# Two-layer trunk: spatial gating, SwiGLU, gated linear attention, SwiGLU, final norm

A Trainium2 kernel in raw Bass, and a series of changes to it. Each change is traced through the code, then its result is given.

Most weights arrive as a stream of units of two 128-row tiles by 512 columns, which the sync queue loads into a four-slot ring `raw`. For each unit the Scalar engine copies a float32r upper part into `w_hi`, the Vector engine subtracts it to leave `w_lo`, and the Tensor engine multiplies the parts in three passes. Product sets alternate between the two halves of the eight PSUM banks, and the Scalar and Vector engines drain one set while the next is multiplied. Counting semaphores order the engines: `landed`, `hi_ready`, `lo_ready` and `units_used` for the ring, `banks_free` and `turned` for PSUM, and one semaphore per hand-over of activations. GpSimd loads most of the constants and sums the squares for the norms, and `arena` is reused by successive phases.

## The inputs

The reference program's inputs, by name, type and shape:

~~~text
x: float32 [1, 512, 1024]
mix_norm: float32 [2, 1024]
a_w_in: float32 [1, 1024, 6144]
a_ln_g: float32 [1, 3072]
a_ln_b: float32 [1, 3072]
a_w_s: float32 [1, 8, 128, 128]
a_b_s: float32 [1, 8, 128]
a_w_out: float32 [1, 3072, 1024]
b_w_in: float32 [1, 1024, 3088]
b_w_g2: float32 [1, 16, 512]
b_b_g: float32 [1, 512]
b_gn_g: float32 [1, 4, 256]
b_w_out: float32 [1, 1024, 1024]
ffn_norm: float32 [2, 1024]
ffn_w_gate: float32 [2, 1024, 2816]
ffn_w_up: float32 [2, 1024, 2816]
ffn_w_down: float32 [2, 2816, 1024]
final_norm: float32 [1024]
~~~

## The kernel

This version passes the check below. Parts that the changes do not touch are left out, as marked.

~~~python
from contextlib import ExitStack, contextmanager
import concourse.bass as bass
from concourse import mybir
ALU = mybir.AluOpType
ACT = mybir.ActivationFunctionType
F32 = mybir.dt.float32
F32R = mybir.dt.float32r
U8 = mybir.dt.uint8
P = 128
T = 512
NW = T // P
D = 1024
ND = D // P
CH = 64
SGW = 3 * D
NG = 8
NC_SG = SGW // P
CT_G = NC_SG // NG
NH = 4
DV = D // NH
DK = D // 2 // NH
RANK = 16
TAU = 16.0
HID = 2816
EPS = 1e-6
UK = 2
UC = 512
RING = 4
LEAD = 7
GROUP = 8
LAST = HID // P - 2 * GROUP
NU = ND // UK
LEVELS = [64, 32, 16, 8, 4, 2, 1]
DIAG = len(LEVELS)
MIX0, FFN0, MIX1, FFN1, FINAL = range(5)
GAIN, LN_G, LN_B, GATE_B, GN_G, N_VEC = 0, 40, 64, 88, 92, 100
UNITS = (6 * NU
# ... lines 38 to 40 left out
SETS = []
# ... lines 42 to 46 left out
def _swiglu_sets(f):
    for s in range(11):
        SETS.append((f"{f}g{s}", NU))
        if s in (3, 7):
            SETS.extend([(f"{f}o{s}0", NU), (f"{f}o{s}1", NU)])
    SETS.extend([(f"{f}oz0", LAST // UK), (f"{f}oz1", LAST // UK)])
# ... lines 53 to 58 left out
ROWSUMS = 1
INDEX = {name: n + ROWSUMS for n, (name, _) in enumerate(SETS)}
def bank(name):
    return 4 * (INDEX[name] % 2)
def units_through(name):
    return sum(n for _, n in SETS[:INDEX[name] - ROWSUMS + 1])
def turned_through(name):
    return ROWSUMS + sum(n == 0 for _, n in SETS[:INDEX[name] - ROWSUMS + 1])
class Count:
    def __init__(self, n=0):
        self.n, self.i, self.per = n, None, 0
    def add(self, k=1):
        self.n += k
        return self.value()
    def value(self, more=0):
        return self.n + more if self.i is None else self.i * self.per + (self.n + more)
@contextmanager
def turns(eng, times, *counts):
    before = [c.n for c, _ in counts]
    with eng.Fori(0, times) as i:
        for c, per in counts:
            c.i, c.per = i, per
        yield i
    for (c, per), n in zip(counts, before):
        assert c.n == n + per, "a count grew by another amount than stated"
        c.i, c.n = None, n + per * times
def build_trunk(nc, x_T, weights, spatial_T, spatial_bias, vectors, w_g2, level_masks, identity, out_T):
    with ExitStack() as ctx:
        top = [(nc.sbuf_base + 31) // 32 * 32]
        def place(name, shape, dt=F32, over=None):
            at = top[0] if over is None else over
            words = 1
            for s in shape[1:]:
                words *= s
            if over is None:
                top[0] = at + (words * (1 if dt == U8 else 4) + 31) // 32 * 32
            t = nc.alloc_sbuf_tensor_at(name, shape, dt, offset=at)
            return t, at
        xT, _ = place("xT", [P, ND, T])
        h_hi, _ = place("h_hi", [P, ND, T], F32R)
        h_lo, _ = place("h_lo", [P, ND, T], F32R)
        y_hi, at_yhi = place("y_hi", [P, GROUP, T], F32R)
        y_lo, at_ylo = place("y_lo", [P, GROUP, T], F32R)
        raw, _ = place("raw", [P, RING, UK * UC])
        w_hi, _ = place("w_hi", [P, RING, UK * UC], F32R)
        w_lo, _ = place("w_lo", [P, RING, UK * UC], F32R)
        arena, _ = place("arena", [P, 17 * 1024])
        sumsq, _ = place("sumsq", [P, T])
        square, _ = place("square", [P, T])
        rstd_row, _ = place("rstd_row", [P, T])
        ident, _ = place("ident", [P, P])
        ones, _ = place("ones", [P, P])
        masks, _ = place("masks", [P, DIAG + 1, P], U8)
        vec, _ = place("vec", [P, N_VEC])
        rstd_col, _ = place("rstd_col", [P, NW])
        eps, _ = place("eps", [P, 1])
        stats, _ = place("stats", [P, NW, 6, 6])
        moments, _ = place("moments", [P, NW, 2])
        ln_rstd, _ = place("ln_rstd", [P, NW])
        glast, _ = place("glast", [P, NH, NW])
        state, _ = place("state", [P, NH, NW - 1, DV], over=at_yhi)
        v_gla, _ = place("v_gla", [P, NW, D], over=at_ylo)
        ps = ctx.enter_context(nc.psum_tensor("ps", [P, 8, T], F32))
        def region(at, a, b):
            return arena[:, at * 1024:at * 1024 + a * b].rearrange("p (a b) -> p a b", a=a)
        v_sg = region(0, NW, SGW)
        ws_T = region(12, NG, P)
        ws_rows = region(13, NG, P)
        bias_s = region(14, NG, P)
        pair = region(15, 4, T)
        s_bias = square[:].rearrange("p (j t) -> p j t", j=4)
        q_T = region(0, NH, T)
        k_T = region(2, NH, T)
        G_T = region(4, NH, T)
        QK = [region(6, NH, T), region(8, NH, T)]
        A_T = region(10, NH, T)
        gate_T = [region(12, NH, T), region(2, NH, T)]
        k_nat = region(14, NH, T)
        rstd_o = region(14, NH, T)
        g2_sb = arena[0:RANK, 16 * 1024:16 * 1024 + NH * DK]
        gz_T = arena[0:RANK, 16 * 1024 + T:17 * 1024]
        o_T = [QK[1], QK[0]]
        o_sq = [q_T, G_T]
        result = region(0, ND, T)
        def sem(name):
            return ctx.enter_context(nc.semaphore(name))
        landed = [sem(f"weights_landed_{i}") for i in range(RING)]
        hi_ready = sem("hi_ready")
        lo_ready = sem("lo_ready")
        units_used = sem("units_used")
        turned = sem("turned")
        banks_free = sem("banks_free")
        x_landed = [sem(f"x_landed_{i}") for i in range(2)]
        spatial_landed = sem("spatial_landed")
        vec_landed = sem("vec_landed")
        late_landed = sem("late_landed")
        g2_landed = sem("g2_landed")
        consts_ready = sem("consts_ready")
        x_ready = sem("x_ready")
        hhi_ready = sem("hhi_ready")
# ... lines 159 to 186 left out
        out_stored = sem("out_stored")
        block = ctx.enter_context(nc.Block())
        @block.sync
        def _(sp):
            for half in range(2):
                sp.dma_start(xT[:, 4 * half:4 * half + 4, :], x_T[:, 4 * half:4 * half + 4, :]).then_inc(
                    x_landed[half], 16)
                sp.dma_start(raw[:, half, :], weights[half]).then_inc(landed[half], 16)
            for slot in range(2, RING):
                sp.dma_start(raw[:, slot, :], weights[slot]).then_inc(landed[slot], 16)
            issued = Count(RING)
            with turns(sp, UNITS // RING - 1, (issued, RING)) as i:
                for slot in range(RING):
                    sp.wait_ge(lo_ready, issued.value(1 - RING))
                    sp.dma_start(raw[:, slot, :], weights[bass.ds(i * RING + (RING + slot), 1), :, :].rearrange(
                        "u p c -> p (u c)")).then_inc(landed[slot], 16)
                    issued.add()
            for tile in range(ND):
                sp.wait_ge(out_ready, tile + 1)
                sp.dma_start(out_T[tile * P:(tile + 1) * P, :], result[:, tile, :]).then_inc(out_stored, 16)
            sp.wait_ge(out_stored, 16 * ND)
        @block.gpsimd
        def _(pool):
            pool.dma_start(ws_T[0:CH], spatial_T[0:CH]).then_inc(spatial_landed, 16)
            pool.dma_start(ws_T[CH:P, :, CH:P], spatial_T[CH:P, :, CH:P]).then_inc(spatial_landed, 16)
            pool.dma_start(bias_s, spatial_bias.partition_broadcast(P)).then_inc(late_landed, 16)
            pool.dma_start(masks[:], level_masks).then_inc(late_landed, 16)
            pool.dma_start(ident[:], identity).then_inc(late_landed, 16)
            nc.gpsimd.memset(ones[:], 1.0).then_inc(consts_ready, 1)
            pool.wait_ge(consts_ready, 1)
            nc.gpsimd.memset(eps[:], EPS).then_inc(consts_ready, 1)
            pool.wait_ge(consts_ready, 2)
            nc.gpsimd.memset(ws_T[CH:P, :, 0:CH], 0.0).then_inc(consts_ready, 1)
            pool.wait_ge(consts_ready, 3)
            for n in range(5 * ND):
                pool.wait_ge(sq_ready, n + 1)
                if n % ND == 0:
                    nc.gpsimd.tensor_copy(sumsq[:], square[:]).then_inc(sum_ready, 1)
                else:
                    pool.wait_ge(sum_ready, n)
                    nc.gpsimd.tensor_tensor(sumsq[:], sumsq[:], square[:], ALU.add).then_inc(sum_ready, 1)
        @block.tensor
        def _(pe):
            used = Count()
            sets = Count()
            y_seen = Count()
            norms = Count()
            h_before = Count()
            def open_set():
                b = 4 * (sets.n % 2)
                if sets.i is not None or sets.n >= 2:
                    pe.wait_ge(banks_free, sets.value(-1))
                sets.add()
                return b
            def three_passes(acc, w_h, w_l, o_h, o_l, weights_stationary, start, stop):
                if weights_stationary:
                    nc.tensor.matmul(acc, w_h, o_l, start=start, stop=False)
                    nc.tensor.matmul(acc, w_h, o_h, start=False, stop=False)
                    return nc.tensor.matmul(acc, w_l, o_h, start=False, stop=stop)
                nc.tensor.matmul(acc, o_h, w_l, start=start, stop=False)
                nc.tensor.matmul(acc, o_h, w_h, start=False, stop=False)
                return nc.tensor.matmul(acc, o_l, w_h, start=False, stop=stop)
            def norm_matmuls(b):
                pe.wait_ge(sum_ready, norms.add() * ND)
                nc.tensor.matmul(ps[:, b + 3, :], ones[:], sumsq[:], start=True, stop=True)
                for w in range(NW):
                    m = nc.tensor.matmul(ps[:, b + 2, w:w + 1], sumsq[:, w * P:(w + 1) * P], ones[:, 0:1],
                                         start=True, stop=True)
                m.then_inc(norm_sums, 1)
# ... lines 256 to 283 left out
            def in_set(**kw):
                product_set(h_hi, h_lo, ND, **kw)
            def out_sets(nk):
                for _ in range(2):
                    product_set(y_hi, y_lo, nk, wait_y=True)
                y_seen.add(nk)
            b = open_set()
            pe.wait_ge(spatial_landed, 32)
            pe.wait_ge(consts_ready, 3)
            for n in range(2):
                m = nc.tensor.matmul(ps[:, b + n, :], ones[:], ws_T[:, 4 * n:4 * n + 4, :], start=True, stop=True)
# ... lines 295 to 312 left out
            def swiglu():
                h_before.add(ND)
                in_set(wait_h=True, norm_inside=True)
                in_set(norm_before=True)
                in_set()
                in_set()
                out_sets(GROUP)
                for _ in range(4):
                    in_set()
                out_sets(GROUP)
                for _ in range(3):
                    in_set()
                out_sets(LAST)
# ... lines 326 to 338 left out
            def pairs(lhs, rhs):
                b = 4 * ((sets.n - 1) % 2)
                for h in range(NH):
                    for w in range(NW):
                        c = slice(w * P, (w + 1) * P)
                        m = nc.tensor.matmul(ps[:, b + h, c], lhs[:, h, c], rhs[:, h, c], start=True, stop=True)
                m.then_inc(turned, 1)
            def level(item):
                open_set()
                pe.wait_ge(qk_ready, item + 1)
                pairs(QK[item % 2], QK[item % 2])
# ... lines 350 to 357 left out
            pe.wait_ge(qk_ready, 5)
            pe.wait_ge(late_landed, 48)
            for h in range(NH):
                for w in range(NW - 1):
# ... lines 362 to 395 left out
            def head_sums():
                pe.wait_ge(opair_ready, NH)
                for h in range(NH):
                    m = nc.tensor.matmul(ps[:, o_bank + h, :], ones[:], o_sq[h // 2][:, 2 * (h % 2), :],
                                         start=True, stop=True)
                m.then_inc(turned, 1)
            in_set(inside=head_sums)
            out_sets(ND)
            swiglu()
            b = open_set()
            norm_matmuls(b)
        @block.scalar
        def _(act):
            unit = Count()
            x_seen, pre, y_seen, norms, squares, diffs = (Count() for _ in range(6))
            def split():
                if unit.i is None and unit.n >= UNITS:
                    return
                slot, rounds = unit.n % RING, 16 * (unit.n // RING + 1)
                act.wait_ge(landed[slot], rounds if unit.i is None else unit.i * (16 * unit.per // RING) + rounds)
                if unit.i is not None or unit.n >= RING:
                    act.wait_ge(units_used, unit.value(1 - RING))
                nc.scalar.copy(w_hi[:, slot, :], raw[:, slot, :]).then_inc(hi_ready, 1)
                unit.add()
            def drain(n, piece=None):
                for j in range(4):
                    if j < n - n % 2:
                        split()
                    if piece is not None:
                        piece(j)
                if n % 2:
                    split()
            def drain_before_turned(piece):
                split()
                for j in range(4):
                    piece(j)
            def splits_put_off():
                for _ in range(NU - 1):
                    split()
            def finish_norm(b):
                act.wait_ge(norm_sums, norms.add())
                nc.scalar.activation(rstd_col[:], ps[:, b + 2, 0:NW], ACT.Sqrt, bias=eps[:, 0:1], scale=1.0 / D)
                nc.scalar.activation(rstd_row[:], ps[:, b + 3, :], ACT.Sqrt, bias=eps[:, 0:1],
                                     scale=1.0 / D).then_inc(root_ready, 1)
            def square_tile(tile):
                if squares.n:
                    act.wait_ge(sum_ready, squares.n)
                nc.scalar.activation(square[:], xT[:, tile, :], ACT.Square).then_inc(sq_ready, 1)
                squares.add()
            def operand_tile(tile, gain):
                nc.scalar.activation(h_hi[:, tile, :], xT[:, tile, :], ACT.Copy,
                                     scale=vec[:, GAIN + gain * ND + tile:GAIN + gain * ND + tile + 1]).then_inc(
                                         hhi_ready, 1)
                square_tile(tile)
            def drain_out(n, gain):
                for half in range(2):
                    def piece(j):
                        if gain is None:
                            x_seen.add()
                            return
                        act.wait_ge(x_ready, x_seen.add())
                        if gain == FINAL:
                            square_tile(4 * half + j)
                        else:
                            operand_tile(4 * half + j, gain)
                    drain(n, piece)
            def upper_y(tile, source):
                act.wait_ge(y_ready, y_seen.add())
                nc.scalar.copy(y_hi[:, tile, :], source).then_inc(yhi_ready, 1)
            def function(tile, f):
                act.wait_ge(pre_ready, pre.add())
                nc.scalar.activation(tile, tile, f).then_inc(fn_ready, 1)
            act.dma_start(vec[:], vectors).then_inc(vec_landed, 16)
            act.wait_ge(vec_landed, 16)
            act.wait_ge(consts_ready, 3)
            for tile in range(ND):
                if tile % 4 == 0:
                    act.wait_ge(x_landed[tile // 4], 16)
                operand_tile(tile, MIX0)
                if tile < RING - 1:
                    split()
            for _ in range(LEAD - RING + 1):
                split()
            finish_norm(bank("v1"))
            act.wait_ge(rstd_ready, norms.n)
            with turns(act, 3, (unit, 2 * NU)) as i:
                for s in range(2):
                    b = bank(f"v{s}")
                    def piece(w):
                        nc.scalar.activation(v_sg[:, w, bass.ds(i * (2 * UC) + s * UC, UC)], ps[:, b + w, :],
                                             ACT.Gelu, scale=rstd_col[:, w:w + 1]).then_inc(v_ready, 1)
                    drain(NU, piece)
            act.wait_ge(var_ready, 1)
            nc.scalar.activation(ln_rstd[:], moments[:, :, 1], ACT.Sqrt, bias=eps[:, 0:1]).then_inc(std_ready, 1)
            for g in range(NC_SG // GROUP):
                for s in range(2):
                    drain_before_turned(lambda j: function(pair[:, j, :], ACT.Gelu))
                    for j in range(4):
                        upper_y(4 * s + j, pair[:, j, :])
                    splits_put_off()
                drain_out(GROUP // UK, FFN0 if g == 2 else None)
            def gate_up(tile0):
                for j in range(2):
                    split()
                    function(pair[:, j, :], ACT.Silu)
                split()
                for j in range(2):
                    upper_y(tile0 + j, pair[:, j, :])
                split()
            def swiglu(f, gain):
                finish_norm(bank(f + "g1"))
                gate_up(0)
                with turns(act, 2, (unit, 24), (pre, 8), (y_seen, 8), (x_seen, ND)):
                    for s in range(1, 4):
                        gate_up(2 * s)
                    drain_out(GROUP // UK, None)
                    gate_up(0)
                for s in range(1, 3):
                    gate_up(2 * s)
                drain_out(LAST // UK, gain)
            swiglu("f", MIX1)
            act.wait_ge(ylo_ready, y_seen.n)
            act.dma_start(g2_sb, w_g2).then_inc(g2_landed, 16)
            finish_norm(bank("q"))
            drain(NU)
            split()
            act.wait_ge(banks_free, INDEX["z"] + 1)
            nc.scalar.activation(QK[0], G_T, ACT.Abs).then_inc(act_own, 1)
            act.wait_ge(act_own, 1)
            nc.scalar.activation(QK[0], QK[0], ACT.Exp, scale=-1.0).then_inc(act_own, 1)
            act.wait_ge(act_own, 2)
            nc.scalar.activation(QK[0], QK[0], ACT.Ln, bias=ones[:, 0:1]).then_inc(softplus_ready, 1)
            splits_put_off()
            def exponential():
                buf = QK[diffs.n % 2]
                act.wait_ge(diff_ready, diffs.add())
                nc.scalar.activation(buf, buf, ACT.Exp, scale=1.0 / TAU).then_inc(exp_ready, 1)
            exponential()
# ... lines 534 to 536 left out
            def v_pieces(half):
                name = f"gv{half}"
                def piece(w):
                    if w == 0:
                        act.wait_ge(units_used, units_through(name))
                    nc.scalar.activation(v_gla[:, w, half * UC:(half + 1) * UC], ps[:, bank(name) + w, :], ACT.Copy,
                                         scale=rstd_col[:, w:w + 1]).then_inc(v_ready, 1)
                drain_before_turned(piece)
            v_pieces(0)
            exponential()
            exponential()
            splits_put_off()
            v_pieces(1)
            exponential()
            exponential()
            splits_put_off()
            drain_before_turned(lambda j: function(gate_T[0][:, j, :], ACT.Silu))
            for _ in range(3):
                exponential()
            for t in range(ND):
                act.wait_ge(o_ready, t + 1)
                nc.scalar.activation(o_sq[t // 4][:, t % 4, :], o_T[t // 4][:, t % 4, :], ACT.Square).then_inc(
                    osq_ready, 1)
            act.wait_ge(turned, turned_through("osum"))
            for h in range(NH):
                nc.scalar.activation(rstd_o[:, h, :], ps[:, bank("osum") + h, :], ACT.Sqrt, bias=eps[:, 0:1],
                                     scale=1.0 / DV).then_inc(oroot_ready, 1)
            for t in range(4):
                upper_y(t, o_T[0][:, t, :])
            splits_put_off()
            drain_before_turned(lambda j: function(gate_T[1][:, j, :], ACT.Silu))
            for t in range(4):
                upper_y(4 + t, o_T[1][:, t, :])
            splits_put_off()
            drain_out(NU, FFN1)
            swiglu("F", FINAL)
            finish_norm(bank("end"))
        @block.vector
        def _(dve):
# ... lines 576 to 578 left out
            x_done, h_done, pre, y_done, norms, v_seen, own, products = (Count() for _ in range(8))
            def split():
                if unit.i is None and unit.n >= UNITS:
                    return
                slot = unit.n % RING
                dve.wait_ge(hi_ready, unit.value(1))
                nc.vector.tensor_tensor(w_lo[:, slot, :], raw[:, slot, :], w_hi[:, slot, :].bitcast(F32),
                                        ALU.subtract).then_inc(lo_ready, 1)
                unit.add()
            def product_banks(n):
                b = 4 * (sets.n % 2)
                dve.wait_ge(units_used, drained.add(n))
                sets.add()
                return b
            def turned_banks(name):
                b = 4 * (sets.n % 2)
                assert sets.i is not None or sets.n == INDEX[name]
                dve.wait_ge(turned, turned_through(name))
                sets.add()
                return b
            def after_own(ins):
                ins.then_inc(dve_own, 1)
                dve.wait_ge(dve_own, own.add())
            def finish_norm():
                dve.wait_ge(root_ready, norms.add())
                nc.vector.reciprocal(rstd_col[:], rstd_col[:])
                nc.vector.reciprocal(rstd_row[:], rstd_row[:]).then_inc(rstd_ready, 1)
                dve.wait_ge(rstd_ready, norms.n)
            def lower_h(tile, gain):
                dve.wait_ge(hhi_ready, h_done.add())
                nc.vector.scalar_tensor_tensor(out=h_lo[:, tile, :], in0=xT[:, tile, :],
                                               scalar=vec[:, GAIN + gain * ND + tile:GAIN + gain * ND + tile + 1],
                                               in1=h_hi[:, tile, :].bitcast(F32), op0=ALU.mult,
                                               op1=ALU.subtract).then_inc(hlo_ready, 1)
            def drain_out(n, gain):
                for half in range(2):
                    b = None
                    for j in range(4):
                        if j < n - n % 2:
                            split()
                        if b is None:
                            b = product_banks(n)
                        tile = 4 * half + j
                        nc.vector.tensor_tensor(xT[:, tile, :], ps[:, b + j, :], xT[:, tile, :], ALU.add).then_inc(
                            x_ready, 1)
                        x_done.add()
                        if gain not in (None, FINAL) and j > 0:
                            lower_h(tile - 1, gain)
                    dve.wait_ge(x_ready, x_done.value())
                    dve.sem_inc(banks_free, 1)
                    if gain not in (None, FINAL):
                        lower_h(4 * half + 3, gain)
                    if n % 2:
                        split()
            def lower_y(tile, source):
                dve.wait_ge(yhi_ready, y_done.add())
                nc.vector.tensor_tensor(y_lo[:, tile, :], source, y_hi[:, tile, :].bitcast(F32),
                                        ALU.subtract).then_inc(ylo_ready, 1)
            def splits_put_off():
                for _ in range(NU - 1):
                    split()
            dve.wait_ge(vec_landed, 16)
            dve.wait_ge(x_landed[0], 16)
            for tile in range(ND):
# ... lines 643 to 645 left out
                if tile < RING - 1:
                    split()
            b = 4 * (sets.n % 2)
            dve.wait_ge(turned, 1)
# ... lines 650 to 652 left out
            for _ in range(LEAD - RING + 1):
                split()
            finish_norm()
            with turns(dve, 3, (unit, 2 * NU), (drained, 2 * NU), (sets, 2), (v_seen, 2 * NW)) as i:
                for s in range(2):
                    for w in range(NW):
                        dve.wait_ge(v_ready, v_seen.add())
                        split()
                        nc.vector.bn_stats(stats[:, w, bass.ds(i * 2 + s, 1), :].rearrange("p a s -> p (a s)"),
                                           v_sg[:, w, bass.ds(i * (2 * UC) + s * UC, UC)]).then_inc(stats_ready, 1)
# ... lines 663 to 671 left out
            for w in range(NW):
                nc.vector.tensor_scalar(v_sg[:, w, :], v_sg[:, w, :], moments[:, w, 0:1], ln_rstd[:, w:w + 1],
                                        ALU.subtract, ALU.mult).then_inc(vhat_ready, 1)
            dve.wait_ge(late_landed, 48)
            for g in range(NC_SG // GROUP):
                for s in range(2):
                    split()
                    b = product_banks(NU)
                    if y_done.n:
# ... lines 681 to 706 left out
                    dve.sem_inc(banks_free, 1)
                    splits_put_off()
                drain_out(GROUP // UK, FFN0 if g == 2 else None)
            def gate_up(tile0):
                def scale(j):
                    nc.vector.tensor_tensor(pair[:, 2 + j, :], ps[:, b + 2 + j, :], rstd_row[:], ALU.mult)
                    nc.vector.tensor_tensor(pair[:, j, :], ps[:, b + j, :], rstd_row[:], ALU.mult).then_inc(
                        pre_ready, 1)
                    pre.add()
                def multiply(j):
                    dve.wait_ge(fn_ready, pre.value(j - 1))
                    nc.vector.tensor_tensor(pair[:, j, :], pair[:, j, :], pair[:, 2 + j, :], ALU.mult).then_inc(
                        y_ready, 1)
                split()
                b = product_banks(NU)
                dve.wait_ge(ylo_ready, y_done.value())
                scale(0)
                split()
                scale(1)
                multiply(0)
                split()
                multiply(1)
                dve.sem_inc(banks_free, 1)
                lower_y(tile0, pair[:, 0, :])
                lower_y(tile0 + 1, pair[:, 1, :])
                split()
            def swiglu(gain):
                finish_norm()
                gate_up(0)
                with turns(dve, 2, (unit, 24), (drained, 24), (sets, 6), (pre, 8), (y_done, 8), (x_done, ND)):
                    for s in range(1, 4):
                        gate_up(2 * s)
                    drain_out(GROUP // UK, None)
                    gate_up(0)
                for s in range(1, 3):
                    gate_up(2 * s)
                drain_out(LAST // UK, gain)
            swiglu(MIX1)
            finish_norm()
            for _ in range(NU):
                split()
            b = product_banks(NU)
            dve.wait_ge(g2_landed, 16)
            nc.vector.tensor_tensor(gz_T, ps[0:RANK, b, :], rstd_row[0:RANK, :], ALU.mult).then_inc(banks_free, 1)
            split()
            b = product_banks(NU)
            for h in range(NH):
# ... lines 754 to 763 left out
            after_own(nc.vector.scalar_tensor_tensor(out=QK[1], in0=G_T, scalar=0.0, in1=QK[0], op0=ALU.min,
                                                     op1=ALU.subtract))
            splits_put_off()
            for h in range(NH):
                for w in range(NW):
# ... lines 769 to 771 left out
            def halves(x, m):
                v = x.rearrange("p h (n s) -> p (h n) s", s=2 * m)
                return v[:, :, 0:m], v[:, :, m:2 * m]
            def differences(item):
                buf = QK[item % 2]
                kind = ITEMS[item]
                if kind == "end":
                    g = G_T.rearrange("p h (n s) -> p (h n) s", s=P)
                    nc.vector.tensor_tensor(buf.rearrange("p h (n s) -> p (h n) s", s=P),
                                            g[:, :, P - 1:P].broadcast_to([P, NH * NW, P]), g,
                                            ALU.subtract).then_inc(diff_ready, 1)
                elif kind == "start":
                    nc.vector.tensor_copy(buf, G_T).then_inc(diff_ready, 1)
                else:
                    g_early, g_late = halves(G_T, kind)
                    early, late = halves(buf, kind)
                    middle = g_early[:, :, kind - 1:kind].broadcast_to([P, NH * T // (2 * kind), kind])
                    nc.vector.tensor_tensor(late, g_late, middle, ALU.subtract)
                    nc.vector.tensor_tensor(early, middle, g_early, ALU.subtract).then_inc(diff_ready, 1)
            def decayed(item):
                buf = QK[item % 2]
                kind = ITEMS[item]
                dve.wait_ge(exp_ready, item + 1)
                if kind == "end":
                    nc.vector.tensor_tensor(buf, buf, k_T, ALU.mult).then_inc(qk_ready, 1)
                elif kind == "start":
                    nc.vector.tensor_tensor(buf, buf, q_T, ALU.mult).then_inc(qk_ready, 1)
                else:
                    early, late = halves(buf, kind)
                    nc.vector.tensor_tensor(late, late, halves(q_T, kind)[1], ALU.mult)
                    nc.vector.tensor_tensor(early, early, halves(k_T, kind)[0], ALU.mult).then_inc(qk_ready, 1)
            def take_level(name, mask):
                dve.wait_ge(banks_free, INDEX[name])
                b = turned_banks(name)
                for h in range(NH):
                    m = nc.vector.copy_predicated(
                        A_T[:, h, :].rearrange("p (w t) -> p w t", w=NW),
                        masks[:, mask:mask + 1, :].broadcast_to([P, NW, P]),
                        ps[:, b + h, :].rearrange("p (w t) -> p w t", w=NW))
                m.then_inc(banks_free, 1)
            def gate(part):
                split()
                b = product_banks(NU)
                for j in range(4):
                    nc.vector.tensor_tensor(gate_T[part][:, j, :], ps[:, b + j, :], rstd_row[:], ALU.mult).then_inc(
                        pre_ready, 1)
                    pre.add()
            def pass_v(half):
                split()
                product_banks(NU)
                dve.wait_ge(v_ready, (6 + half + 1) * NW)
                dve.sem_inc(banks_free, 1)
            differences(0)
            differences(1)
            for h in range(NH):
                split()
                if h == 0:
                    b = product_banks(NU)
                m = nc.vector.tensor_tensor(k_T[:, h, :], ps[:, b + h, :], rstd_row[:], ALU.mult)
            m.then_inc(banks_free, 1)
            dve.wait_ge(banks_free, INDEX["k"] + 1)
            decayed(0)
            decayed(1)
            pass_v(0)
            take_level("L0", 0)
            differences(2)
            take_level("L1", 1)
            differences(3)
            decayed(2)
            decayed(3)
            splits_put_off()
            pass_v(1)
            take_level("L2", 2)
            differences(4)
            take_level("L3", 3)
            differences(5)
            decayed(4)
            decayed(5)
            splits_put_off()
            gate(0)
            dve.wait_ge(fn_ready, pre.n)
            dve.sem_inc(banks_free, 1)
            b = turned_banks("KT")
            nc.vector.tensor_copy(k_nat[:, :, 0:(NW - 1) * P], ps[:, b:b + NH, 0:(NW - 1) * P]).then_inc(banks_free, 1)
            differences(6)
            take_level("Ld", DIAG)
            decayed(6)
            take_level("L4", 4)
            differences(7)
            decayed(7)
            b = turned_banks("KV0")
            after_own(nc.vector.tensor_copy(state[:, :, 0, :], ps[:, b:b + NH, 0:DV]))
            dve.wait_ge(glast_ready, 1)
            for h in range(NH):
                m = nc.vector.scalar_tensor_tensor(out=state[:, h, 1, :], in0=state[:, h, 0, :],
                                                   scalar=glast[:, h, 1:2], in1=ps[:, b + h, DV:2 * DV],
                                                   op0=ALU.mult, op1=ALU.add)
            m.then_inc(banks_free, 1)
            dve.wait_ge(banks_free, INDEX["KV0"] + 1)
            b = turned_banks("KV1")
            for h in range(NH):
                m = nc.vector.scalar_tensor_tensor(out=state[:, h, 2, :], in0=state[:, h, 1, :],
                                                   scalar=glast[:, h, 2:3], in1=ps[:, b + h, 0:DV],
                                                   op0=ALU.mult, op1=ALU.add)
            m.then_inc(banks_free, 1)
# ... lines 877 to 883 left out
                    nc.vector.tensor_copy(o_T[part][:, j, :], ps[:, b + j, :]).then_inc(o_ready, 1)
                dve.wait_ge(o_ready, 4 * part + 4)
                dve.sem_inc(banks_free, 1)
            for h in range(NH):
                sq = o_sq[h // 2]
                dve.wait_ge(osq_ready, 2 * h + 2)
                nc.vector.tensor_tensor(sq[:, 2 * (h % 2), :], sq[:, 2 * (h % 2), :], sq[:, 2 * (h % 2) + 1, :],
                                        ALU.add).then_inc(opair_ready, 1)
            b = turned_banks("osum")
            dve.wait_ge(oroot_ready, NH)
            dve.sem_inc(banks_free, 1)
            after_own(nc.vector.reciprocal(rstd_o, rstd_o))
            for t in range(ND):
                m = nc.vector.tensor_tensor(o_T[t // 4][:, t % 4, :], o_T[t // 4][:, t % 4, :], rstd_o[:, t // 2, :],
                                            ALU.mult)
            after_own(m)
            def gated(part):
                for j in range(4):
                    t = 4 * part + j
                    o = o_T[part][:, j, :]
                    nc.vector.scalar_tensor_tensor(out=o, in0=o, scalar=vec[:, GN_G + t:GN_G + t + 1],
                                                   in1=gate_T[part][:, j, :], op0=ALU.mult,
                                                   op1=ALU.mult).then_inc(y_ready, 1)
                for j in range(4):
                    lower_y(4 * part + j, o_T[part][:, j, :])
            gated(0)
            splits_put_off()
            gate(1)
            dve.wait_ge(fn_ready, pre.n)
            dve.sem_inc(banks_free, 1)
            gated(1)
            splits_put_off()
            drain_out(NU, FFN1)
            swiglu(FINAL)
            finish_norm()
            for tile in range(ND):
                nc.vector.scalar_tensor_tensor(out=result[:, tile, :], in0=xT[:, tile, :],
                                               scalar=vec[:, GAIN + FINAL * ND + tile:GAIN + FINAL * ND + tile + 1],
                                               in1=rstd_row[:], op0=ALU.mult, op1=ALU.mult).then_inc(out_ready, 1)
ITEMS = [64, 32, 16, 8, "end", 4, 2, 1, "start"]
def _tiles(w, col, width):
    return [w[k * P:(k + UK) * P, col:col + width].reshape(UK, P, width) for k in range(0, w.shape[0], UK)]
def _weight_stream(np, a_w_in, a_w_out, b_w_in, b_w_out, gate, up, down):
    units = []
    def one(w, col, k0=0, nk=None):
        nk = w.shape[0] // P if nk is None else nk
        for k in range(k0, k0 + nk, UK):
            units.append(w[k * P:(k + UK) * P, col:col + UC].reshape(UK, P, UC).transpose(1, 0, 2))
    def swiglu(g, u, d):
        for s in range(11):
            for k in range(0, ND, UK):
                both = [w[k * P:(k + UK) * P, s * 256:(s + 1) * 256].reshape(UK, P, 256) for w in (g, u)]
                units.append(np.concatenate(both, axis=2).transpose(1, 0, 2))
            if s in (3, 7):
                for half in range(2):
                    one(d, half * UC, (s - 3) * 2, GROUP)
        for half in range(2):
            one(d, half * UC, 2 * GROUP, LAST)
# ... lines 942 to 948 left out
    swiglu(gate[0], up[0], down[0])
    low_rank = np.zeros((D, UC), b_w_in.dtype)
    low_rank[:, 0:RANK] = b_w_in[:, 6 * UC:6 * UC + RANK]
    one(low_rank, 0)
    for s in (0, 1, 2, 3, 4, 5):
        one(b_w_in, s * UC)
    for half in range(2):
        one(b_w_out, half * UC)
    swiglu(gate[1], up[1], down[1])
    assert len(units) == UNITS
    return np.stack(units).reshape(UNITS, P, UK * UC)
def kernel(**inputs):
    import numpy as np
    import concourse.bacc as bacc
    from concourse.bass_utils import run_bass_kernel_spmd
    a = {n: np.asarray(v) for n, v in inputs.items()}
    columns = [np.stack([a["mix_norm"][0], a["ffn_norm"][0], a["mix_norm"][1], a["ffn_norm"][1],
                         a["final_norm"]]).reshape(5 * ND, P),
               a["a_ln_g"].reshape(-1, P), a["a_ln_b"].reshape(-1, P), a["b_b_g"].reshape(-1, P),
               a["b_gn_g"].reshape(-1, P)]
    at = np.arange(P)
    key, query = at[:, None], at[None, :]
    level_masks = [(key // (2 * m) == query // (2 * m)) & (key % (2 * m) < m) & (query % (2 * m) >= m)
                   for m in LEVELS] + [key == query]
    arrays = {
        "x_T": a["x"][0].T.reshape(ND, P, T).transpose(1, 0, 2),
        "weights": _weight_stream(np, a["a_w_in"][0], a["a_w_out"][0], a["b_w_in"][0], a["b_w_out"][0],
                                  a["ffn_w_gate"], a["ffn_w_up"], a["ffn_w_down"]),
        "spatial_T": a["a_w_s"][0].transpose(2, 0, 1),
        "spatial_bias": a["a_b_s"][0],
        "vectors": np.concatenate(columns).T,
        "w_g2": a["b_w_g2"][0],
        "level_masks": np.stack(level_masks, axis=1).astype(np.uint8),
        "identity": np.eye(P, dtype=np.float32),
    }
    arrays = {n: np.ascontiguousarray(v) for n, v in arrays.items()}
    nc = bacc.Bacc("TRN2", target_bir_lowering=False, num_devices=1)
    args = {n: nc.dram_tensor(n, v.shape, mybir.dt.from_np(v.dtype), kind="ExternalInput").ap()
            for n, v in arrays.items()}
    out_T = nc.dram_tensor("out_T", (D, T), F32, kind="ExternalOutput").ap()
    build_trunk(nc, out_T=out_T, **args)
    run = run_bass_kernel_spmd(nc, [arrays], core_ids=[0])
    return np.ascontiguousarray(run.results[0]["out_T"].T)[None]
~~~

## The check

Each version is built for the chip and then run in the instruction-level simulator with its race detector on. The run must end, and the outputs must be finite and agree with the reference within bounds. A version can fail by a data race (a PSUM bank conflict among them), a semaphore race, a deadlock, NaN or inf, wrong values, a read of memory that it has not written, or a refusal by the build. The simulator fills memory that was never written with NaN and refuses most reads of bytes that still belong to an earlier tile.

## Change 1, to the kernel above

~~~diff
--- before.py
+++ after.py
@@ -839,7 +839,6 @@
             differences(3)
             decayed(2)
             decayed(3)
-            splits_put_off()
             pass_v(1)
             take_level("L2", 2)
             differences(4)
@@ -847,7 +846,6 @@
             differences(5)
             decayed(4)
             decayed(5)
-            splits_put_off()
             gate(0)
             dve.wait_ge(fn_ready, pre.n)
             dve.sem_inc(banks_free, 1)
@@ -907,12 +905,10 @@
                 for j in range(4):
                     lower_y(4 * part + j, o_T[part][:, j, :])
             gated(0)
-            splits_put_off()
             gate(1)
             dve.wait_ge(fn_ready, pre.n)
             dve.sem_inc(banks_free, 1)
             gated(1)
-            splits_put_off()
             drain_out(NU, FFN1)
             swiglu(FINAL)
             finish_norm()
~~~

The change removes the four `splits_put_off()` calls that the Vector engine makes after `decayed(3)`, `decayed(5)`, `gated(0)` and `gated(1)`, and leaves the Scalar engine's calls in place. Two things are to be checked: whether `lo_ready` reaches every count that must precede the `units_used` value `product_banks` waits for, and whether the sync queue's refills of `raw` still get the `lo_ready` counts they await.

At the end of `swiglu(MIX1)` the Vector engine has made 7 + 24 + 48 + 66 = 145 splits. Its printed calls then add 4, 1 and 3 up to the first `differences`, 4 in the loop for `k_T`, and 1 in each `pass_v`, which makes 159. `pass_v(1)` waits for 158 used units, so it still gets through. The `split()` that opens `gate(0)` brings `lo_ready` to 160. `drained` was 138 and grows by 4 for each of six sets, so `product_banks(NU)` in `gate(0)` waits for `units_used` at 162.

Units 160 and 161 belong to that set. `three_passes` reads `w_l`, so the Tensor engine needs `lo_ready` at 161 before unit 160. Every later Vector `split()` stands behind the wait for 162 on the same in-order queue. The Vector engine waits for the Tensor engine, which waits for the Vector engine.

The refill of unit `u` waits for `lo_ready` at `u - 3`. Unit 163 gets its 160, but unit 164 never gets 161, and the Scalar engine then stops on `landed`. The kernel deadlocks.

Verdict: it deadlocks.

Result: the version deadlocked.

~~~text
DeadlockException: Deadlock detected!
simulate(): machine quiescent with 45 timeline(s) still parked — deadlock:
  core 0 I-229: parked on SemWait { wait: SyncWait { sync_type: semaphore, id: 119, ant_name: Some("sq_ready"), wait_mode: sem_ge_imm, wait_value: Some(25), wait_reg: None }, receive_overhead_ns: 35 }
  core 0 I-231: parked on DeviceAcquire { device: Engine { engine: Pool, component: WAIT_STAGE }, role: OTHER, parts: DeviceParts { mask: 65535, mode: 0 } }
  core 0 I-4347: parked on DeviceAcquire { device: Engine { engine: PE, component: WAIT_STAGE }, role: OTHER, parts: DeviceParts { mask: 65535, mode: 0 } }
  core 0 I-4347: parked on SemWait { wait: SyncWait { sync_type: semaphore, id: 105, ant_name: Some("lo_ready"), wait_mode: sem_ge_imm, wait_value: Some(161), wait_reg: None }, receive_overhead_ns: 29 }
[cut]
~~~

## Change 2, to the kernel above

~~~diff
--- before.py
+++ after.py
@@ -419,7 +419,7 @@
                 unit.add()
             def drain(n, piece=None):
                 for j in range(4):
-                    if j < n - n % 2:
+                    if j < n:
                         split()
                     if piece is not None:
                         piece(j)
~~~

The change makes the loop in the Scalar engine's `drain` call `split()` for every `j < n`, and keeps the further `split()` that follows the loop when `n` is odd. Two things are to be checked: whether each `units_used` count awaited in `split()` is reachable without work the Scalar engine has yet to issue, and whether `w_hi` and `hi_ready` stay in step with the Vector engine's `split()`.

`LAST // UK` is 3, so the Scalar engine now makes four splits in each half of that `drain_out`. In `swiglu("f", MIX1)` it enters with `unit.n` at 7 + 24 + 48 + 60 = 139, and the first half awaits `units_used` at 136, 137, 138 and 139. The drained sets end at unit 137. Unit 138 holds rows 0 to 255 of `low_rank`, for tiles 0 and 1 of `h_hi` and `h_lo`, which the first half makes, so 139 arrives.

The second half starts at 143. `j` 0 awaits 140, which needs tiles 2 and 3, and `piece(0)` makes tile 4. `j` 1 awaits 141, so unit 140, rows 512 to 767, must be multiplied with tiles 4 and 5. Tile 5 is written by `piece(1)`, behind this wait, and `lower_h` for it awaits that write. Scalar waits for Tensor, Tensor for Vector, Vector for Scalar: a deadlock.

The Vector `split()` takes `hi_ready` as a lower bound. A refill of `raw` waits for `lo_ready` of the slot's previous unit, and the Scalar `split()` for its `units_used`, so `w_hi` is never overwritten early.

Verdict: it deadlocks.

Result: the version deadlocked.

~~~text
DeadlockException: Deadlock detected!
simulate(): machine quiescent with 23 timeline(s) still parked — deadlock:
  core 0 I-220: parked on SemWait { wait: SyncWait { sync_type: semaphore, id: 119, ant_name: Some("sq_ready"), wait_mode: sem_ge_imm, wait_value: Some(22), wait_reg: None }, receive_overhead_ns: 8 }
  core 0 I-3790: parked on DeviceAcquire { device: Engine { engine: PE, component: WAIT_STAGE }, role: OTHER, parts: DeviceParts { mask: 65535, mode: 0 } }
  core 0 I-3790: parked on SemWait { wait: SyncWait { sync_type: semaphore, id: 118, ant_name: Some("hlo_ready"), wait_mode: sem_ge_imm, wait_value: Some(22), wait_reg: None }, receive_overhead_ns: 29 }
  core 0 I-3791: parked on DeviceAcquire { device: Engine { engine: PE, component: WAIT_STAGE }, role: OTHER, parts: DeviceParts { mask: 65535, mode: 0 } }
[cut]
~~~

## Change 3, to the kernel above

~~~diff
--- before.py
+++ after.py
@@ -122,6 +122,7 @@
         def region(at, a, b):
             return arena[:, at * 1024:at * 1024 + a * b].rearrange("p (a b) -> p a b", a=a)
         v_sg = region(0, NW, SGW)
+        masks_in = region(0, DIAG + 1, P)
         ws_T = region(12, NG, P)
         ws_rows = region(13, NG, P)
         bias_s = region(14, NG, P)
@@ -210,7 +211,7 @@
             pool.dma_start(ws_T[0:CH], spatial_T[0:CH]).then_inc(spatial_landed, 16)
             pool.dma_start(ws_T[CH:P, :, CH:P], spatial_T[CH:P, :, CH:P]).then_inc(spatial_landed, 16)
             pool.dma_start(bias_s, spatial_bias.partition_broadcast(P)).then_inc(late_landed, 16)
-            pool.dma_start(masks[:], level_masks).then_inc(late_landed, 16)
+            pool.dma_start(masks_in, level_masks).then_inc(late_landed, 16)
             pool.dma_start(ident[:], identity).then_inc(late_landed, 16)
             nc.gpsimd.memset(ones[:], 1.0).then_inc(consts_ready, 1)
             pool.wait_ge(consts_ready, 1)
@@ -218,6 +219,8 @@
             pool.wait_ge(consts_ready, 2)
             nc.gpsimd.memset(ws_T[CH:P, :, 0:CH], 0.0).then_inc(consts_ready, 1)
             pool.wait_ge(consts_ready, 3)
+            pool.wait_ge(late_landed, 48)
+            nc.gpsimd.tensor_copy(masks[:], masks_in).then_inc(consts_ready, 1)
             for n in range(5 * ND):
                 pool.wait_ge(sq_ready, n + 1)
                 if n % ND == 0:
@@ -478,6 +481,7 @@
                 split()
             finish_norm(bank("v1"))
             act.wait_ge(rstd_ready, norms.n)
+            act.wait_ge(consts_ready, 4)
             with turns(act, 3, (unit, 2 * NU)) as i:
                 for s in range(2):
                     b = bank(f"v{s}")
@@ -978,7 +982,7 @@
         "spatial_bias": a["a_b_s"][0],
         "vectors": np.concatenate(columns).T,
         "w_g2": a["b_w_g2"][0],
-        "level_masks": np.stack(level_masks, axis=1).astype(np.uint8),
+        "level_masks": np.stack(level_masks, axis=1).astype(np.float32),
         "identity": np.eye(P, dtype=np.float32),
     }
     arrays = {n: np.ascontiguousarray(v) for n, v in arrays.items()}
~~~

The change ships the masks as float32, loads them into `masks_in` in the arena, has GpSimd copy them into `masks`, and makes the Scalar engine wait for `consts_ready` at 4. Two things are to be checked: whether every write of `v_sg` over `masks_in` comes after that copy has read it, and whether `masks` is complete before `copy_predicated` in `take_level` reads it.

`masks_in` covers 8 x 128 = 1024 words at the start of `arena`, the words of `v_sg[:, 0, 0:1024]`. The first writers of `v_sg` are the Gelu pieces inside `with turns(act, 3, (unit, 2 * NU)) as i:`. Before them the Scalar queue holds `act.wait_ge(consts_ready, 4)`. Three memsets bring `consts_ready` to 3, and only the new `tensor_copy` brings it to 4, on completion. Its read of `masks_in` is therefore over before any Gelu write. The copy itself waits for `late_landed` at 48, the full count of three GpSimd loads that wait for nothing, so `masks_in` is filled and no circle forms. The other waits on `consts_ready` ask for 3 or less and are still met.

`copy_predicated` runs on the Vector engine in `take_level`. Long before it the Vector engine executes `dve.wait_ge(v_ready, v_seen.add())`, and `v_ready` is raised only by Scalar pieces issued after the wait for 4. The completed write of `masks` thus precedes every reader, and the copy turns 0.0 and 1.0 into bytes 0 and 1.

Verdict: it passes the check.

Result: the version passed the check.

## Change 4, to the kernel above

~~~diff
--- before.py
+++ after.py
@@ -419,12 +419,10 @@
                 unit.add()
             def drain(n, piece=None):
                 for j in range(4):
-                    if j < n - n % 2:
+                    if j < n:
                         split()
                     if piece is not None:
                         piece(j)
-                if n % 2:
-                    split()
             def drain_before_turned(piece):
                 split()
                 for j in range(4):
~~~

The change makes the Scalar engine's `drain` call `split()` before each piece with `j < n`, and drops the `split()` that followed the loop when `n` was odd. Two things are to be checked: whether the `units_used` count awaited by the moved `split()` is reachable before the pieces after it have run, and whether the units split per `drain` match those the Vector engine's `drain_out` splits.

`n` is odd only in `drain_out(LAST // UK, gain)`, where it is 3. `swiglu("f", MIX1)` enters it with `unit.n` at 7 + 24 + 48 + 60 = 139. The awaited `units_used` counts are 136, 137, 138 in the first half and 139, 140, 141 in the second, now at `j` 0, 1, 2. The drained sets end at unit 137 and use y tiles finished in `gate_up`, so 138 needs no piece. Units 138 and 139 meet h tiles 0 to 3, made in the first half.

Count 141 needs unit 140, rows 512 to 767 of `low_rank`, with tiles 4 and 5. `piece(0)` and `piece(1)` now stand before that wait, and the Vector engine reaches `lower_h(tile - 1, gain)` for tile 5 at its own `j` 2, where it makes no split; its earlier splits take units that the Scalar engine has split by its own `j` 1. In `swiglu("F", FINAL)` all units are split already and `split()` returns.

`drain_out` on the Vector engine splits at `j` 0 and 1 and once after the loop: three, as on the Scalar engine. Its last split follows all four `x_ready` increments, so pieces 2 and 3 never wait for it.

Verdict: it passes the check.

Result: the version passed the check.

## Change 5, on top of change 3

~~~diff
--- before.py
+++ after.py
@@ -481,7 +481,6 @@
                 split()
             finish_norm(bank("v1"))
             act.wait_ge(rstd_ready, norms.n)
-            act.wait_ge(consts_ready, 4)
             with turns(act, 3, (unit, 2 * NU)) as i:
                 for s in range(2):
                     b = bank(f"v{s}")
~~~

The change removes the Scalar engine's wait for `consts_ready` at 4 before the loop that writes `v_sg`. Two things are to be checked: whether the waits in `finish_norm` and on `rstd_ready` order the GpSimd read of `masks_in` before the first Gelu write to `v_sg`, and whether the GpSimd write of `masks` is ordered before `copy_predicated` in `take_level` reads it.

The GpSimd queue issues the `tensor_copy` from `masks_in` before its loop over `sq_ready`, and each pass of that loop raises `sum_ready` once. On the Scalar engine `square_tile` executes `act.wait_ge(sum_ready, squares.n)` for counts 1 to 7 before the Gelu loop. `finish_norm` then waits for `norm_sums`, raised after `pe.wait_ge(sum_ready, norms.add() * ND)` at 8. In "GPSIMD Engine Reference" the Trainium skill states that a core starts the next instruction once its share of the current one is finished, and that an instruction completes when all eight cores are done. One `sum_ready` increment therefore means that every core has finished its share of the mask copy. The read of `masks_in` is over before Gelu overwrites those words in `v_sg`.

The same completion covers the write of `masks`. The Vector engine passes `dve.wait_ge(root_ready, norms.add())` early in its stream, and `root_ready` follows `norm_sums` and so the eight sums. `take_level` comes much later on that queue, so `copy_predicated` reads finished bytes. The remaining waits on `consts_ready` ask for at most 3.

Verdict: it passes the check.

Result: the version passed the check.

## Change 6, to the kernel above

~~~diff
--- before.py
+++ after.py
@@ -978,7 +978,7 @@
         "spatial_bias": a["a_b_s"][0],
         "vectors": np.concatenate(columns).T,
         "w_g2": a["b_w_g2"][0],
-        "level_masks": np.stack(level_masks, axis=1).astype(np.uint8),
+        "level_masks": np.stack(level_masks, axis=1).astype(np.float32),
         "identity": np.eye(P, dtype=np.float32),
     }
     arrays = {n: np.ascontiguousarray(v) for n, v in arrays.items()}
~~~

The change builds the host array `level_masks` as float32 instead of uint8, while the SBUF tensor `masks` stays uint8 and is still filled by one DMA from the GpSimd queue. Two things are to be checked: whether that DMA may convert float32 to uint8 between `level_masks` and `masks`, and whether `masks` then holds the zero and nonzero bytes that `copy_predicated` in `take_level` needs.

`level_masks` becomes a float32 DRAM tensor through `mybir.dt.from_np(v.dtype)`, and `masks` is placed as `[P, DIAG + 1, P]` in `U8`. The transfer is `pool.dma_start(masks[:], level_masks)`, issued from GpSimd. The Trainium skill, in "DMA: Bandwidth & Descriptors", ties a cast during a DMA to exactly that issuing engine. The conversion is therefore allowed. Both sides have 128 x 8 x 128 elements, and the destination receives one byte per element, 1024 bytes in each partition, which is what `place` reserves for `masks`.

The host values come from boolean comparisons, so they are 0.0 and 1.0, and both convert exactly to bytes 0 and 1. `copy_predicated` thus gets the same zero and nonzero pattern for the seven levels and for `DIAG`. The load still adds 16 to `late_landed`, with 16 each from `bias_s` and `ident`. The Vector engine executes `dve.wait_ge(late_landed, 48)` before its first `take_level`, and 48 is reached only when all three transfers have landed. Every mask byte is in place before it is read.

Verdict: it passes the check.

Result: the version passed the check.
